# Gated convolution and pooling mixer block with RMS norms and SwiGLU FFN

A Trainium2 kernel in raw Bass for eight cores, and a series of changes to it. Each change is traced through the code, then its result is given.

Each of eight cores handles 2048 tokens in two passes of `TT = 1024`: an RMS norm into the transposed buffer `uT`, convolution and pooling branches, a gated merge with residual into `h1`, then a second norm into `vT`, an FFN and a final norm. `Sched` records one instruction list per engine and maps every tracked SBUF and PSUM operand to 64-byte granules per 32-partition group. For each recorded operation `_deps` finds earlier writers and readers of those granules, and `_waits` adds semaphore waits on their counts, an engine's own count included except on PE. Weights stream through a 21-slot ring loaded from the POOL queue, where `take` asserts that a unit's load is already recorded and `rel` frees slots. The START string orders the first pass's loads (L), statistics (A), scaling (B), PE transposes (T), evictions (E) and first matmuls (G, H).

## The inputs

The reference program's inputs, by name, type and shape, before any split over the cores:

~~~text
x: float32 [4, 4096, 1024]
meta_tokens: float32 [16, 1024]
g_mix: float32 [1, 1024]
w_in: float32 [1, 1024, 5120]
b_gate: float32 [1, 2048]
w_dw: float32 [1, 31, 1024]
b_dw: float32 [1, 1024]
ln_g: float32 [1, 1024]
ln_b: float32 [1, 1024]
w_conv_out: float32 [1, 1024, 1024]
w_pool: float32 [1, 4, 256, 256]
pool_scale: float32 [1, 1024]
w_pool_out: float32 [1, 1024, 1024]
w_o: float32 [1, 1024, 1024]
g_ffn: float32 [1, 1024]
w_ffn_gate: float32 [1, 1024, 2816]
w_ffn_up: float32 [1, 1024, 2816]
w_ffn_down: float32 [1, 2816, 1024]
g_final: float32 [1024]
~~~

## The kernel

This version passes the check below.

~~~python
import numpy as np
import ml_dtypes
import concourse.bass as bass
import concourse.mybir as mybir
from concourse.bass_utils import run_bass_kernel_spmd
F32 = mybir.dt.float32
BF16 = mybir.dt.bfloat16
ALU = mybir.AluOpType
AF = mybir.ActivationFunctionType
D = 1024
KC = 8
SEQ = 4096
BATCH = 4
NMETA = 16
DFF = 2816
NFC = DFF // 128
NCORES = 8
TOK = 2048
TT = 1024
NT = TOK // TT
NB = TT // 512
HALO = 15
EXT = TT + 2 * HALO + 1
REPW = EXT - 3
EXTP = 1056
XROWS = TOK + 2 * HALO + 2
WINS = (2, 4, 8, 16)
RMS_EPS = 1e-6
LN_EPS = 1e-5
GRAN = 64
PSUM_G0 = 10_000_000
RING = 21
UNIT = 1024
PC_BGA, PC_BGB, PC_BDW, PC_LNG, PC_LNB, PC_PSC = 0, 8, 16, 24, 32, 40
PC_COLS = 48
P1_STEPS = ["v0", "v1", "p6", "v2", "p7", "c0", "v3", "c1", "w3", "p4", "v4", "c2", "p5", "v5", "c3", "w2",
            "p2", "v6", "c4", "v7", "c5", "p3", "w1", "p0", "c6", "w0", "p1", "c7"]
P2_STEPS = ["G0", "G1", "P0", "P1", "G2", "P2", "G3", "Y0.0", "Y1.0", "Y2.0", "Y0.1", "Y1.1", "Y2.1", "P3", "Y3.0", "Y3.1"]
for _c in range(4, KC):
    P2_STEPS += [f"G{_c}", f"P{_c}", f"Y{_c}.0", f"Y{_c}.1"]
START = """L3 I4 A0 B0 T0 I4 L4 A1 E0d W1 B1 T1 I4 L5 A2 E1d W1 B2 T2 A3 E2d B3 G00 T3 L6 A4 E3a W1 B4 H00 T4 L7 A5 E4d W1 B5
V00 G10 T5 C0 A6 E5a W1 B6 H10 G01 T6 A7 E6d W1 B7 V10 H01 T7 A8 E7a V01 B8 G11 H11 T8 W2 E8d G02 H02 V11 V02 R0
G12 H12 V12 S0""".split()
def unit_order():
    names = []
    for st in P1_STEPS:
        c = st[1:]
        if st[0] == "v":
            names += [f"val{c}", f"gate{c}"]
        elif st[0] == "p":
            names.append(f"pool{c}")
        elif st[0] == "c":
            names.append(f"cl{c}")
        elif st[0] == "w":
            names += [f"pr{2 * int(c)}", f"pr{2 * int(c) + 1}"]
    for st in P2_STEPS:
        c = st[1:].split(".")[0]
        if st[0] == "G":
            names += [f"gA{c}", f"gB{c}"]
        elif st[0] == "Y" and f"co{c}" not in names:
            names.append(f"co{c}")
    names += [f"wo{k}" for k in range(KC)]
    for f in range(NFC):
        names += [f"fg{f}", f"fu{f}"]
    names += [f"fd{h}_{t}" for h in range(2) for t in range(NFC // 2)]
    return names
UNITS = unit_order()
NU = len(UNITS)
class Prod:
    def __init__(self, sem, inc):
        self.sem = sem
        self.inc = inc
        self.count = 0
class Rec(Prod):
    def __init__(self, name, sem, is_pe=False):
        super().__init__(sem, 1)
        self.name = name
        self.is_pe = is_pe
        self.ops = []
        self.waited = {}
class Sched:
    def __init__(self, nc):
        self.nc = nc
        self.bases = {}
        self.lw = {}
        self.rd = {}
        self.gcache = {}
    def gran(self, ap):
        name = ap.tensor.name
        if name not in self.bases:
            return ()
        key = (name, ap.offset, tuple(ap.ap), str(ap.dtype))
        g = self.gcache.get(key)
        if g is not None:
            return g
        base = self.bases[name]
        esz = mybir.dt.size(ap.dtype)
        dims = [(int(s), int(c)) for (s, c) in list(ap.ap)[1:]]
        if not dims:
            dims = [(1, 1)]
        ls, lc = dims[-1]
        outer = dims[:-1]
        span = ((lc - 1) * abs(ls) + 1) * esz if ls != 0 else esz
        pitch, parts = int(ap.ap[0][0]), int(ap.ap[0][1])
        p0, free = (int(ap.offset) // pitch, int(ap.offset) % pitch) if pitch > 0 else (0, int(ap.offset))
        groups = range(p0 // 32, (p0 + parts - 1) // 32 + 1)
        offs = [free * esz]
        for (s, c) in outer:
            if s == 0 or c == 1:
                continue
            offs = [o + i * s * esz for o in offs for i in range(c)]
        gs = set()
        for o in offs:
            lo = (base + o)
            hi = lo + span
            gs.update(4 * t + q for t in range(lo // GRAN, (hi - 1) // GRAN + 1) for q in groups)
        g = frozenset(gs)
        self.gcache[key] = g
        return g
    def _deps(self, rg, wg, prod, val):
        deps = {}
        def upd(p, v):
            if deps.get(p, 0) < v:
                deps[p] = v
        lw, rd = self.lw, self.rd
        for g in rg:
            w = lw.get(g)
            if w is not None:
                upd(*w)
        for g in wg:
            w = lw.get(g)
            if w is not None:
                upd(*w)
            r = rd.get(g)
            if r:
                for p, v in r.items():
                    upd(p, v)
        for g in rg:
            r = rd.get(g)
            if r is None:
                rd[g] = {prod: val}
            else:
                r[prod] = val
        for g in wg:
            lw[g] = (prod, val)
            rd[g] = None
        return deps
    def _waits(self, rec, deps):
        for p, v in deps.items():
            if p is rec:
                if rec.is_pe:
                    continue
                assert v <= rec.count, "self-dependency on unsignaled op"
            if rec.waited.get(p, 0) >= v:
                continue
            rec.waited[p] = v
            rec.ops.append(("wait", p.sem, v))
    def _sets(self, reads, writes, xr, xw):
        rg = set(xr)
        for a in reads:
            rg.update(self.gran(a))
        wg = set(xw)
        for a in writes:
            wg.update(self.gran(a))
        return rg, wg
    def op(self, rec, fn, reads, writes, signal=True, xr=(), xw=()):
        rg, wg = self._sets(reads, writes, xr, xw)
        deps = self._deps(rg, wg, rec, rec.count + 1)
        self._waits(rec, deps)
        rec.ops.append(("ins", fn, signal))
        if signal:
            rec.count += 1
    def dma(self, rec, dsem, out_ap, in_ap, xr=(), xw=(), val=None):
        rg, wg = self._sets([in_ap], [out_ap], xr, xw)
        if val is None:
            val = dsem.count + 16
        deps = self._deps(rg, wg, dsem, val)
        self._waits(rec, deps)
        rec.ops.append(("dma", out_ap, in_ap, dsem.sem))
        dsem.count += 16
    def wait_prod(self, rec, prod):
        if prod.count > 0 and rec.waited.get(prod, 0) < prod.count:
            rec.waited[prod] = prod.count
            rec.ops.append(("wait", prod.sem, prod.count))
def replay(e, rec):
    for o in rec.ops:
        if o[0] == "wait":
            e.wait_ge(o[1], o[2])
        elif o[0] == "ins":
            r = o[1](e)
            if o[2]:
                r.then_inc(rec.sem, 1)
        else:
            e.dma_start(out=o[1], in_=o[2]).then_inc(o[3], 16)
def build_nc():
    nc = bass.Bass("TRN2", target_bir_lowering=False)
    S = Sched(nc)
    xe = nc.dram_tensor("xe", [XROWS, D], F32, kind="ExternalInput")
    wst = nc.dram_tensor("wst", [NU, 128, UNIT], F32, kind="ExternalInput")
    wp_d = nc.dram_tensor("wpt", [4, 128, 512], F32, kind="ExternalInput")
    pc_d = nc.dram_tensor("pc", [128, PC_COLS], F32, kind="ExternalInput")
    gb_d = nc.dram_tensor("gb", [128, 3 * D], F32, kind="ExternalInput")
    id_d = nc.dram_tensor("ident", [128, 128], BF16, kind="ExternalInput")
    ic_d = nc.dram_tensor("invc", [128, 32], F32, kind="ExternalInput")
    out_d = nc.dram_tensor("out", [TOK, D], F32, kind="ExternalOutput")
    base0 = (nc.sbuf_base + 63) // 64 * 64
    top = nc.sbuf_top
    def alloc_at(name, shape, dt, off):
        t = nc.alloc_sbuf_tensor_at(name, list(shape), dt, offset=off)
        S.bases[t.name] = off
        return t
    class Area:
        def __init__(self, start, end):
            self.cur = start
            self.end = end
        def get(self, name, shape, dt):
            size = int(np.prod(shape[1:])) * mybir.dt.size(dt)
            off = self.cur
            self.cur += (size + 63) // 64 * 64
            assert self.cur <= self.end, (name, self.cur, self.end)
            return alloc_at(name, shape, dt, off)
    fix = Area(base0, top)
    ring = [fix.get(f"wr{i}", [128, UNIT], BF16) for i in range(RING)]
    wpf = fix.get("wpf", [128, KC, D], BF16)
    uT = fix.get("uT", [128, KC, EXTP], BF16)
    gb = fix.get("gb_s", [128, 3, D], F32)
    pc = fix.get("pc_s", [128, PC_COLS], F32)
    ident = fix.get("ident_s", [128, 128], BF16)
    ones = fix.get("ones_s", [128, 128], F32)
    nhalf = fix.get("nhalf_s", [128, 16], F32)
    hsum = fix.get("hsum", [128, 8, 16], F32)
    lnst = fix.get("lnst", [128, 32], F32)
    invc = fix.get("invc_s", [128, 32], F32)
    NST = 12
    stats = fix.get("stats", [128, NST, 16], F32)
    tmp8 = fix.get("tmp8", [128, 16], F32)
    R0 = fix.cur
    NUB = 4
    ff = Area(R0, top)
    h1 = [ff.get(f"h1_{s}", [128, D], F32) for s in range(8)]
    vT = ff.get("vT", [128, KC, TT], BF16)
    f_start = ff.cur
    fT = ff.get("fT", [128, NFC, TT], BF16)
    f_end = ff.cur
    sgf = [ff.get(f"sgf{i}", [128, 512], F32) for i in range(2)]
    s_end = ff.cur
    xt = [ff.get(f"xt{i}", [128, D], F32) for i in range(3)]
    ub_start = ff.cur
    ub = [ff.get(f"ub{i}", [128, D], BF16) for i in range(NUB)]
    sqj = ff.get("sqj", [128, D], BF16)
    m0 = Area(R0, f_start)
    d_sb = m0.get("d_sb", [128, KC, NB, 512], F32)
    m2T = m0.get("m2T", [128, KC, TT], BF16)
    actT = alloc_at("actT", [128, KC, NB, 1024], BF16, R0)
    m1 = Area(f_start, f_end)
    aT = [m1.get(f"aT{i}", [128, EXTP], BF16) for i in range(3)]
    m1d = Area(ub_start, ub_start + NUB * 2048 + 2048)
    rep = [(m1 if i < 2 else m1d).get(f"rep{i}", [128, 4, EXTP], BF16) for i in range(3)]
    wpt = [m1.get(f"wpt{i}", [128, 512], F32) for i in range(2)]
    wps = [m1.get(f"wps{i}", [128, 512], BF16) for i in range(4)]
    s1 = m1.get("s1", [128, EXTP], F32)
    s2 = m1.get("s2", [128, EXTP], F32)
    psb = m1.get("psb", [128, EXTP], F32)
    m1b = Area(f_end, s_end)
    sg = [m1b.get(f"sg{i}", [128, 512], F32) for i in range(2)]
    m1c = Area(s_end, s_end + 12288)
    acc_s = m1c.get("acc_s", [128, NB, 512], F32)
    acc_q = m1c.get("acc_q", [128, NB, 512], F32)
    sq = [m1c.get(f"sq{i}", [128, 512], F32) for i in range(2)]
    m2 = Area(f_start, s_end)
    mergedT = m2.get("mergedT", [128, KC, TT], BF16)
    m2b = Area(ub_start, ub_start + NUB * 2048)
    sgA = [(m2 if i < 6 else m2b).get(f"sgA{i}", [128, 512], F32) for i in range(8)]
    sgB = [(m2 if i < 6 else m2b).get(f"sgB{i}", [128, 512], F32) for i in range(8)]
    tn = [m2.get(f"tn{i}", [128, 512], F32) for i in range(4)]
    psum = []
    for i in range(8):
        t = nc.alloc_psum_tensor(f"ps{i}", [128, 512], F32)
        S.bases[t.name] = PSUM_G0 * GRAN + i * 2048
        psum.append(t)
    psum_bf = [p.bitcast(BF16) for p in psum]
    bank = [0]
    def nb():
        b = bank[0]
        bank[0] = (b + 1) % 8
        return b
    def sem(name):
        return nc.alloc_semaphore(name)
    PE = Rec("pe", sem("s_pe"), is_pe=True)
    ACT = Rec("act", sem("s_act"))
    DVE = Rec("dve", sem("s_dve"))
    POOL = Rec("pool", sem("s_pool"))
    SP = Rec("sp", sem("s_sp"))
    gb_sem = [Prod(sem(f"d_gb{i}"), 16) for i in range(3)]
    tr_sem = [Prod(sem(f"d_tr{i}"), 16) for i in range(2)]
    wpt_sem = [Prod(sem(f"d_wpt{i}"), 16) for i in range(2)]
    cst = [Prod(sem(f"d_cst{i}"), 16) for i in range(3)]
    ring_sem = [Prod(sem(f"d_wr{i}"), 16) for i in range(RING)]
    xt_sem = [Prod(sem(f"d_xt{i}"), 16) for i in range(3)]
    xh_sem = [Prod(sem(f"d_xh{i}"), 16) for i in range(8)]
    out_sem = [Prod(sem(f"d_out{i}"), 16) for i in range(9)]
    rep_sem = [Prod(sem(f"d_rep{i}"), 16) for i in range(3)]
    def pcc(col, c):
        return pc[:, col + c:col + c + 1]
    seq = [n for i in range(NT) for n in range(NU) if i == 0 or not UNITS[n].startswith("pr")]
    wstate = {"next": 0, "li": 0, "freed": 0, "lead": 8}
    def load_next():
        li = wstate["next"]
        n = seq[li]
        S.dma(POOL, ring_sem[li % RING], ring[li % RING][:], wst.ap()[n])
        wstate["next"] = li + 1
    def prefetch(limit=None):
        end = min(len(seq), wstate["freed"] + RING)
        if limit is not None:
            end = min(end, wstate["next"] + limit)
        while wstate["next"] < end:
            load_next()
    def take(name):
        li = wstate["li"]
        assert UNITS[seq[li]] == name, (UNITS[seq[li]], name)
        assert li < wstate["next"], name
        wstate["li"] = li + 1
        return ring[li % RING]
    def rel(k=1):
        wstate["freed"] += k
        room = wstate["li"] + wstate["lead"] - wstate["next"]
        if room > 0:
            prefetch(min(room, k + 1))
    stat_i = [0]
    def stat_slot():
        i = stat_i[0]
        stat_i[0] = (i + 1) % NST
        return stats[:, i, :]
    def mm(out, lhsT, rhs, start, stop, signal):
        S.op(PE, lambda e: e.matmul(out, lhsT=lhsT, rhs=rhs, start=start, stop=stop),
             [lhsT, rhs], [out], signal=signal)
    def mm8(bk, w, rhs_of, n, cc=0):
        for k in range(KC):
            mm(psum[bk][:, 0:n], w[:, k * 128:(k + 1) * 128], rhs_of(k), k == 0, k == KC - 1, k == KC - 1)
    def rms_rstd(src, n):
        st = stat_slot()
        ms, rs, me = st[0:n, 0:1], st[0:n, 1:2], st[0:n, 2:3]
        S.op(ACT, lambda e: e.activation(out=sqj[0:n, :], in_=src, func=AF.Square, scale=1.0 / 32.0, accum_out=ms),
             [src], [sqj[0:n, :], ms])
        S.op(DVE, lambda e: e.tensor_scalar(out=me, in0=ms, scalar1=RMS_EPS, scalar2=None, op0=ALU.add), [ms], [me])
        S.op(POOL, lambda e: e.tensor_tensor(out=rs, in0=me, in1=nhalf[0:n, 0:1], op=ALU.pow), [me, nhalf[0:n, 0:1]], [rs])
        return rs
    def norm_chain(src, n, gidx, q):
        norm_scale(src, n, gidx, q, rms_rstd(src, n))
    def norm_scale(src, n, gidx, q, rs):
        u = ub[q][0:n, :]
        g_ap = gb[0:n, gidx, :]
        S.op(DVE, lambda e: e.scalar_tensor_tensor(out=u, in0=src, scalar=rs, in1=g_ap, op0=ALU.mult, op1=ALU.mult),
             [src, rs, g_ap], [u])
    def transpose_mm(n, q):
        b = nb()
        pb = psum_bf[b]
        idn = ident[0:n, 0:n]
        for k in range(KC):
            o = pb[:, k * 128:k * 128 + n]
            i_ = ub[q][0:n, k * 128:(k + 1) * 128]
            S.op(PE, lambda e, o=o, i_=i_: e.transpose(out=o, in_=i_, identity=idn), [i_, idn], [o],
                 signal=(k == KC - 1))
        return b
    def transpose_evict(n, dstT, col0, b, eng=None):
        pb = psum_bf[b]
        src3 = pb[:].rearrange("p (k c) -> p k c", k=KC)[:, :, 0:n]
        dst3 = dstT[:, :, col0:col0 + n]
        if eng is DVE:
            S.op(DVE, lambda e: e.tensor_copy(out=dst3, in_=src3), [src3], [dst3])
        else:
            S.op(ACT, lambda e: e.activation(out=dst3, in_=src3, func=AF.Copy), [src3], [dst3])
    def xbar_transpose(rec, dsem, out_ap, in_ap):
        rg, wg = S._sets([in_ap], [out_ap], (), ())
        S._waits(rec, S._deps(rg, wg, dsem, dsem.count + 16))
        dsem.count += 16
        rec.ops.append(("ins", lambda e: e.dma_start_transpose(out_ap, in_ap).then_inc(dsem.sem, 16), False))
    def norm_transpose(n, dstT, col0, q, eng=None):
        transpose_evict(n, dstT, col0, transpose_mm(n, q), eng)
    SUBS = [(r, min(128, EXT - r)) for r in range(0, EXT, 128)]
    xbuf = {}
    def s0_load(i, idx):
        r, n = SUBS[idx]
        row0 = i * TT + r
        if i == 0 and idx < 8:
            buf, sm = h1[idx], xh_sem[idx]
        else:
            buf, sm = xt[idx % 3], xt_sem[idx % 3]
        xbuf[(i, idx)] = buf
        n = (n + 15) // 16 * 16
        S.dma(SP, sm, buf[0:n, :], xe.ap()[row0:row0 + n, :])
    def s0_chain(i, idx):
        r, n = SUBS[idx]
        n = (n + 15) // 16 * 16
        norm_chain(xbuf[(i, idx)][0:n, :], n, 0, idx % NUB)
    def s0_transpose(i, idx):
        r, n = SUBS[idx]
        n = (n + 15) // 16 * 16
        xbar_transpose(SP, tr_sem[idx % 2], uT[:, :, r:r + n], ub[idx % NUB][0:n, :])
    COLS = [(0, 352), (352, 352), (704, 351)]
    vg_w = {}
    def half_mm(c, bi, w):
        if c not in vg_w:
            vg_w[c] = (take(f"val{c}"), take(f"gate{c}"))
        c0, n = COLS[bi]
        bk = nb()
        mm8(bk, vg_w[c][w], lambda k: uT[:, k, c0:c0 + n], n)
        return bk
    def vg_mm(c, bi):
        if bi == 0:
            vg_w.pop(c, None)
        bg = half_mm(c, bi, 1)
        return half_mm(c, bi, 0), bg
    def vg_evict(c, bi, banks):
        bv, bg = banks
        c0, n = COLS[bi]
        sgo = sg[bi % 2][:, 0:n]
        pgi, pvi = psum[bg][:, 0:n], psum[bv][:, 0:n]
        ao = aT[c % 3][:, c0:c0 + n]
        S.op(ACT, lambda e: e.activation(out=sgo, in_=pgi, func=AF.Tanh, scale=0.5), [pgi], [sgo])
        S.op(DVE, lambda e: e.scalar_tensor_tensor(out=ao, in0=sgo, scalar=1.0, in1=pvi, op0=ALU.add, op1=ALU.mult),
             [pvi, sgo], [ao])
    def vg_block(c, bi):
        vg_evict(c, bi, vg_mm(c, bi))
    def im2col(c):
        st = c % 3
        tot = rep_sem[st].count + 16 * 16
        for s_ in range(4):
            for j in range(4):
                o = rep[st][32 * s_:32 * s_ + 32, j, 0:REPW]
                i_ = aT[c % 3][32 * j:32 * j + 32, s_:s_ + REPW]
                S.dma(SP, rep_sem[st], o, i_, val=tot)
    def vg_done(c):
        rel(2)
        im2col(c)
    def conv(c):
        st = c % 3
        bia = pcc(PC_BDW, c)
        cl = take(f"cl{c}")
        for b in range(NB):
            bc = nb()
            for q in range(8):
                for j in range(4):
                    o = psum[bc][32 * j:32 * j + 32, :]
                    lt = cl[:, (j * 8 + q) * 32:(j * 8 + q + 1) * 32]
                    r_ = rep[st][:, j, b * 512 + 4 * q:b * 512 + 4 * q + 512]
                    S.op(PE, lambda e, o=o, lt=lt, r_=r_, q=q, j=j: e.matmul(
                        o, lhsT=lt, rhs=r_, start=(q == 0), stop=(q == 7), tile_position=(0, 32 * j)),
                        [lt, r_], [o], signal=(q == 7 and j == 3))
            dso, pci = d_sb[:, c, b, :], psum[bc][:]
            S.op(ACT, lambda e, dso=dso, pci=pci: e.activation(out=dso, in_=pci, func=AF.Identity, bias=bia, scale=0.5),
                 [pci, bia], [dso])
            sqo = acc_q[:, b, :] if c == 0 else sq[b][:]
            S.op(ACT, lambda e, dso=dso, sqo=sqo: e.activation(out=sqo, in_=dso, func=AF.Square), [dso], [sqo])
            if c > 0:
                a_s, a_q = acc_s[:, b, :], acc_q[:, b, :]
                p_s = d_sb[:, 0, b, :] if c == 1 else a_s
                S.op(DVE, lambda e, a_s=a_s, p_s=p_s, dso=dso: e.tensor_tensor(out=a_s, in0=p_s, in1=dso, op=ALU.add),
                     [p_s, dso], [a_s])
                S.op(DVE, lambda e, a_q=a_q, sqo=sqo: e.tensor_tensor(out=a_q, in0=a_q, in1=sqo, op=ALU.add),
                     [a_q, sqo], [a_q])
        rel(1)
    def poolcols(i, c):
        wp = take(f"pool{c}")
        for (c0, n) in COLS:
            bp = nb()
            mm8(bp, wp, lambda k: uT[:, k, c0:c0 + n], n)
            po, pi_ = psb[:, c0:c0 + n], psum[bp][:, 0:n]
            S.op(ACT, lambda e, po=po, pi_=pi_: e.activation(out=po, in_=pi_, func=AF.Copy), [pi_], [po])
        rel(1)
        g = c // 2
        w = WINS[g]
        srcb, width = psb, EXT
        step, tgl = 1, 0
        while step < w:
            dstb = (s1, s2)[tgl]
            nw = width - step
            a0, a1, do = srcb[:, 0:nw], srcb[:, step:step + nw], dstb[:, 0:nw]
            S.op(DVE, lambda e, do=do, a0=a0, a1=a1: e.tensor_tensor(out=do, in0=a0, in1=a1, op=ALU.add), [a0, a1], [do])
            srcb, width = dstb, nw
            step *= 2
            tgl ^= 1
        off = HALO - w // 2
        Sw, pm = srcb[:, off:off + TT], psb[:, HALO:HALO + TT]
        mo = m2T[:, c, :]
        S.op(DVE, lambda e: e.scalar_tensor_tensor(out=mo, in0=Sw, scalar=1.0 / w, in1=pm, op0=ALU.mult, op1=ALU.subtract),
             [Sw, pm], [mo])
        if i == NT - 1:
            Sw8 = srcb[:, off + TT - 8:off + TT]
            ic8 = invc[:, g * 8:(g + 1) * 8]
            p8 = psb[:, HALO + TT - 8:HALO + TT]
            t8 = tmp8[:, 0:8]
            mo8 = m2T[:, c, TT - 8:TT]
            S.op(DVE, lambda e: e.tensor_tensor(out=t8, in0=Sw8, in1=ic8, op=ALU.mult), [Sw8, ic8], [t8])
            S.op(DVE, lambda e: e.tensor_tensor(out=mo8, in0=t8, in1=p8, op=ALU.subtract), [t8, p8], [mo8])
    def wp_load(g):
        S.dma(SP, wpt_sem[g % 2], wpt[g % 2][:], wp_d.ap()[g])
    def wp_scale(g):
        for k in range(2):
            so, si, sc = wps[g][:, k * 256:(k + 1) * 256], wpt[g % 2][:, k * 256:(k + 1) * 256], pcc(PC_PSC, 2 * g + k)
            S.op(DVE, lambda e, so=so, si=si, sc=sc: e.tensor_scalar(out=so, in0=si, scalar1=sc, scalar2=None, op0=ALU.mult),
                 [si, sc], [so])
    def wpool(g):
        rows = [take(f"pr{2 * g + k}") for k in range(2)]
        for cc in range(2):
            for h in range(2):
                bw = nb()
                for k in range(2):
                    mm(psum[bw][:], wps[g][:, k * 256 + cc * 128:k * 256 + cc * 128 + 128],
                       rows[k][:, h * 512:(h + 1) * 512], k == 0, k == 1, k == 1)
                wo_, wi = wpf[:, 2 * g + cc, h * 512:(h + 1) * 512], psum[bw][:]
                S.op(ACT, lambda e, wo_=wo_, wi=wi: e.activation(out=wo_, in_=wi, func=AF.Copy), [wi], [wo_])
        rel(2)
    def ln_sums(b):
        bk = nb()
        for w, acc in ((0, acc_s), (1, acc_q)):
            for j in range(4):
                o = psum[bk][:, w * 4 + j:w * 4 + j + 1]
                mm(o, acc[:, b, j * 128:j * 128 + 128], ones[:, 0:1], True, True, w == 1 and j == 3)
        mean4, msq4, rstd4 = (lnst[:, b * 16 + 4 * k:b * 16 + 4 * k + 4] for k in range(3))
        ps4, pq4 = psum[bk][:, 0:4], psum[bk][:, 4:8]
        S.op(DVE, lambda e: e.tensor_scalar(out=mean4, in0=ps4, scalar1=1.0 / D, scalar2=None, op0=ALU.mult), [ps4], [mean4])
        S.op(DVE, lambda e: e.tensor_tensor(out=msq4, in0=mean4, in1=mean4, op=ALU.mult), [mean4], [msq4])
        S.op(DVE, lambda e: e.scalar_tensor_tensor(out=msq4, in0=pq4, scalar=1.0 / D, in1=msq4, op0=ALU.mult, op1=ALU.subtract),
             [pq4, msq4], [msq4])
        S.op(DVE, lambda e: e.tensor_scalar(out=msq4, in0=msq4, scalar1=LN_EPS, scalar2=None, op0=ALU.add), [msq4], [msq4])
        S.op(POOL, lambda e: e.tensor_tensor(out=rstd4, in0=msq4, in1=nhalf[:, 0:4], op=ALU.pow), [msq4, nhalf[:]], [rstd4])
    def ln_spread(b, w):
        src = lnst[:, b * 16 + 8 * w:b * 16 + 8 * w + 4]
        dg = tn[w * 2 + b][:]
        o3 = dg.rearrange("p (j t) -> p j t", j=4)
        i0 = ident[:].unsqueeze(1).to_broadcast([128, 4, 128])
        i1 = src.unsqueeze(2).to_broadcast([128, 4, 128])
        S.op(DVE, lambda e: e.tensor_tensor(out=o3, in0=i0, in1=i1, op=ALU.mult), [ident[:], src], [dg])
    def ln_bcast(b, w):
        bm = nb()
        dg = tn[w * 2 + b][:]
        mm(psum[bm][:], ones[:], dg, True, True, True)
        dst, pmi = (acc_s, acc_q)[w][:, b, :], psum[bm][:]
        S.op(ACT, lambda e: e.activation(out=dst, in_=pmi, func=AF.Copy), [pmi], [dst])
    ti = [0]
    lnq = []
    def ln_chunk(c, b):
        mean, rstd = acc_s[:, b, :], acc_q[:, b, :]
        t = tn[ti[0] % 4][:]
        ti[0] += 1
        dso, ao = d_sb[:, c, b, :], actT[:, c, b, 0:512]
        lg, lb = pcc(PC_LNG, c), pcc(PC_LNB, c)
        S.op(DVE, lambda e: e.tensor_tensor(out=t, in0=dso, in1=mean, op=ALU.subtract), [dso, mean], [t])
        S.op(DVE, lambda e: e.tensor_tensor(out=t, in0=t, in1=rstd, op=ALU.mult), [t, rstd], [t])
        S.op(ACT, lambda e: e.activation(out=ao, in_=t, func=AF.Silu, bias=lb, scale=lg), [t, lg, lb], [ao])
    def ln_step():
        if lnq:
            c, b = lnq.pop(0)
            ln_chunk(c, b)
    ln_plan = {
        (0, 0): (lambda: ln_sums(0),),
        (0, 1): (lambda: ln_sums(1),),
        (0, 2): (lambda: ln_spread(0, 0), lambda: ln_spread(0, 1)),
        (0, 3): (lambda: ln_bcast(0, 0), lambda: ln_spread(1, 0), lambda: ln_spread(1, 1)),
        (1, 0): (lambda: ln_bcast(0, 1), lambda: lnq.extend((k, 0) for k in range(KC))),
        (1, 1): (lambda: ln_bcast(1, 0),),
        (1, 2): (lambda: ln_bcast(1, 1), lambda: lnq.extend((k, 1) for k in range(KC))),
    }
    def gates(c):
        wa, wb = take(f"gA{c}"), take(f"gB{c}")
        g = 0
        for b in range(NB):
            c0 = HALO + b * 512
            for w, dst, col in ((wa, sgA, PC_BGA), (wb, sgB, PC_BGB)):
                bk = nb()
                mm8(bk, w, lambda k: uT[:, k, c0:c0 + 512], 512)
                o, p_, bia = dst[(c % 4) * 2 + b][:], psum[bk][:], pcc(col, c)
                S.op(ACT, lambda e, o=o, p_=p_, bia=bia: e.activation(out=o, in_=p_, func=AF.Tanh, bias=bia, scale=0.5),
                     [p_, bia], [o])
                for fn in ln_plan.get((c, g), ()):
                    fn()
                ln_step()
                g += 1
        rel(2)
    def pool_out(c):
        for b in range(NB):
            bk = nb()
            for k in range(KC):
                mm(psum[bk][:], wpf[:, k, c * 128:(c + 1) * 128], m2T[:, k, b * 512:(b + 1) * 512], k == 0, k == KC - 1, k == KC - 1)
            t, p_ = sgB[(c % 4) * 2 + b][:], psum[bk][:]
            S.op(DVE, lambda e, t=t, p_=p_: e.scalar_tensor_tensor(out=t, in0=t, scalar=1.0, in1=p_, op0=ALU.add, op1=ALU.mult),
                 [p_, t], [t])
            ln_step()
    co_w = {}
    def conv_out(c, b):
        if b == 0:
            co_w[c] = take(f"co{c}")
        w = co_w[c]
        bk = nb()
        mm8(bk, w, lambda k: actT[:, k, b, 0:512], 512)
        ta, tb, p_ = sgA[(c % 4) * 2 + b][:], sgB[(c % 4) * 2 + b][:], psum[bk][:]
        mo = mergedT[:, c, b * 512:(b + 1) * 512]
        S.op(DVE, lambda e: e.scalar_tensor_tensor(out=ta, in0=ta, scalar=1.0, in1=p_, op0=ALU.add, op1=ALU.mult), [ta, p_], [ta])
        S.op(DVE, lambda e: e.tensor_tensor(out=mo, in0=ta, in1=tb, op=ALU.add), [ta, tb], [mo])
        ln_step()
    def xres_load(i, s):
        r0 = i * TT + HALO + s * 128
        S.dma(SP, xt_sem[s % 3], xt[s % 3][:], xe.ap()[r0:r0 + 128, :])
    def wo_tile(i, s, wos):
        for h in range(2):
            bo = nb()
            for k in range(KC):
                mm(psum[bo][:], mergedT[:, k, s * 128:(s + 1) * 128], wos[k][:, h * 512:(h + 1) * 512],
                   k == 0, k == KC - 1, k == KC - 1 or (h == 1 and s == 7))
            ho, xi, poi = h1[s][:, h * 512:(h + 1) * 512], xt[s % 3][:, h * 512:(h + 1) * 512], psum[bo][:]
            S.op(DVE, lambda e, ho=ho, xi=xi, poi=poi: e.scalar_tensor_tensor(out=ho, in0=poi, scalar=0.5, in1=xi,
                                                                              op0=ALU.mult, op1=ALU.add), [poi, xi], [ho])
        if s + 3 < 8:
            xres_load(i, s + 3)
    ff_w = {}
    fi = [0]
    def ffn(f, b):
        if b == 0:
            ff_w[f] = (take(f"fg{f}"), take(f"fu{f}"))
        wg, wu = ff_w[f]
        bg, bu = nb(), nb()
        mm8(bg, wg, lambda k: vT[:, k, b * 512:(b + 1) * 512], 512)
        mm8(bu, wu, lambda k: vT[:, k, b * 512:(b + 1) * 512], 512)
        so, pgi, pui = sgf[fi[0] % 2][:], psum[bg][:], psum[bu][:]
        fi[0] += 1
        fo = fT[:, f, b * 512:(b + 1) * 512]
        S.op(ACT, lambda e: e.activation(out=so, in_=pgi, func=AF.Silu), [pgi], [so])
        S.op(DVE, lambda e: e.tensor_tensor(out=fo, in0=pui, in1=so, op=ALU.mult), [pui, so], [fo])
        if b == NB - 1:
            rel(2)
    def down(i, h):
        wd = []
        for s in range(8):
            bd = nb()
            for jf in range(NFC):
                t, j = jf // 2, jf % 2
                if s == 0 and j == 0:
                    wd.append(take(f"fd{h}_{t}"))
                last_use = s == 7 and j == 1
                mm(psum[bd][:], fT[:, jf, s * 128:(s + 1) * 128], wd[t][:, j * 512:(j + 1) * 512],
                   jf == 0, jf == NFC - 1, jf == NFC - 1 or last_use)
                if last_use and h == 0:
                    rel(1)
            ho, pdi = h1[s][:, h * 512:(h + 1) * 512], psum[bd][:]
            S.op(DVE, lambda e, ho=ho, pdi=pdi: e.tensor_tensor(out=ho, in0=pdi, in1=ho, op=ALU.add), [pdi, ho], [ho])
            sh = hsum[:, s, h:h + 1]
            S.op(ACT, lambda e, ho=ho, sh=sh: e.activation(out=sqj[:, 0:512], in_=ho, func=AF.Square, scale=1.0 / 32.0,
                                                           accum_out=sh), [ho], [sqj[:, 0:512], sh])
            if h == 1:
                st = stat_slot()
                me, rs = st[:, 0:1], st[:, 1:2]
                s0_, s1_ = hsum[:, s, 0:1], hsum[:, s, 1:2]
                S.op(DVE, lambda e, me=me, s0_=s0_, s1_=s1_: e.scalar_tensor_tensor(
                    out=me, in0=s0_, scalar=RMS_EPS, in1=s1_, op0=ALU.add, op1=ALU.add), [s0_, s1_], [me])
                S.op(POOL, lambda e, me=me, rs=rs: e.tensor_tensor(out=rs, in0=me, in1=nhalf[:, 0:1], op=ALU.pow),
                     [me, nhalf[:, 0:1]], [rs])
                r0 = i * TT + s * 128
                parts = 2 if (s == 7 and i == NT - 1) else 1
                w_ = D // parts
                for p_ in range(parts):
                    hs, gf = h1[s][:, p_ * w_:(p_ + 1) * w_], gb[:, 2, p_ * w_:(p_ + 1) * w_]
                    S.op(DVE, lambda e, hs=hs, rs=rs, gf=gf: e.scalar_tensor_tensor(out=hs, in0=hs, scalar=rs, in1=gf,
                                                                                    op0=ALU.mult, op1=ALU.mult), [hs, rs, gf], [hs])
                    S.dma((ACT, SP)[p_], (out_sem[s], out_sem[8])[p_], out_d.ap()[r0:r0 + 128, p_ * w_:(p_ + 1) * w_], hs)
        if h == 1:
            rel(NFC // 2)
    def run_p1(i, steps):
        for st in steps:
            k = int(st[1:])
            if st[0] == "v":
                for bi in range(3):
                    vg_block(k, bi)
                vg_done(k)
            elif st[0] == "p":
                poolcols(i, k)
            elif st[0] == "c":
                conv(k)
            elif i == 0:
                wpool(k)
    zt = alloc_at("zt", [128, 512], BF16, f_start)
    grow = alloc_at("grow", [1, D], F32, f_start + 1024)
    g_sem = Prod(sem("d_grow"), 16)
    S.dma(SP, g_sem, grow[:], gb_d.ap()[0:1, 0:D])
    s0_load(0, 0)
    S.dma(SP, cst[0], ident[:], id_d.ap())
    s0_load(0, 1)
    s0_load(0, 2)
    s0_load(0, 8)
    S.op(POOL, lambda e: e.memset(zt[:], 0.0), [], [zt[:]])
    S.op(POOL, lambda e: e.memset(nhalf[:], -0.5), [], [nhalf[:]])
    S.op(POOL, lambda e: e.memset(ones[:], 1.0), [], [ones[:]])
    warm_i, warm_o = nhalf[:, 0:1], stats[:, 0, 3:4]
    S.op(ACT, lambda e: e.activation(out=warm_o, in_=warm_i, func=AF.Silu), [warm_i], [warm_o])
    S.wait_prod(POOL, xh_sem[0])
    prefetch(2)
    def idle_mm(k):
        b_ = nb()
        for j in range(k):
            mm(psum[b_][:], zt[:, 0:128], zt[:], True, True, j == k - 1)
    idle_mm(4)
    for h in range(2):
        b_ = nb()
        g_i, g_p, g_o = grow[:, h * 512:(h + 1) * 512], psum[b_][:], gb[:, 0, h * 512:(h + 1) * 512]
        mm(g_p, ones[0:1, :], g_i, True, True, True)
        S.op(DVE, lambda e, g_o=g_o, g_p=g_p: e.tensor_copy(out=g_o, in_=g_p), [g_p], [g_o])
    rs0 = {}
    def row_a(k):
        r, n = SUBS[k]
        rs0[k] = rms_rstd(xbuf[(0, k)][0:n, :], n)
    def row_b(k):
        r, n = SUBS[k]
        norm_scale(xbuf[(0, k)][0:n, :], n, 0, k % NUB, rs0[k])
    tb = {}
    def row_t(k):
        tb[k] = transpose_mm(SUBS[k][1], k % NUB)
    def row_e(k, eng):
        r, n = SUBS[k]
        transpose_evict(n, uT, r, tb[k], eng)
    vb = {}
    for st in START:
        k = int(st[1])
        if st[0] == "L":
            S.wait_prod(SP, xh_sem[k - 3])
            s0_load(0, k)
        elif st[0] == "C":
            S.dma(SP, cst[1], pc[:], pc_d.ap())
            wp_load(3)
            wp_load(2)
        elif st[0] == "S":
            wp_scale(3)
            wp_scale(2)
            wp_load(1)
            wp_load(0)
        elif st[0] == "W":
            prefetch(k)
        elif st[0] == "G":
            vb[st] = half_mm(k, int(st[2]), 1)
        elif st[0] == "H":
            vb[st] = half_mm(k, int(st[2]), 0)
        elif st[0] == "V":
            vg_evict(k, int(st[2]), (vb["H" + st[1:]], vb["G" + st[1:]]))
        elif st[0] == "I":
            idle_mm(int(st[1:]))
        elif st[0] == "R":
            im2col(k)
        elif st[0] == "E":
            row_e(k, DVE if st[2] == "d" else ACT)
        else:
            {"A": row_a, "B": row_b, "T": row_t}[st[0]](k)
    for i in range(NT):
        if i == 0:
            rel(2)
            im2col(1)
            rel(2)
        else:
            run_p1(i, P1_STEPS[:2])
        for st in P1_STEPS[2:]:
            run_p1(i, [st])
            if i == 0 and st == "c0":
                wp_scale(1)
                wp_scale(0)
            if i == 0 and st == "c3":
                wstate["lead"] = RING
        if i == 0:
            S.dma(SP, cst[2], invc[:], ic_d.ap())
            S.dma(SP, gb_sem[1], gb[:, 1, :], gb_d.ap()[:, D:2 * D])
            S.dma(SP, gb_sem[2], gb[:, 2, :], gb_d.ap()[:, 2 * D:3 * D])
        if i == 0:
            hb = pc[:, PC_BGA:PC_BGA + 16]
            S.op(DVE, lambda e: e.tensor_scalar(out=hb, in0=hb, scalar1=0.5, scalar2=None, op0=ALU.mult), [hb], [hb])
        for st in P2_STEPS:
            c = int(st[1])
            if st[0] == "G":
                gates(c)
            elif st[0] == "P":
                pool_out(c)
            else:
                conv_out(c, int(st[3]))
                if st[3] == "1":
                    rel(1)
            if st == "Y2.1":
                for s in range(3):
                    xres_load(i, s)
        assert not lnq
        wos = [take(f"wo{k}") for k in range(KC)]
        prs = None
        for s in range(8):
            wo_tile(i, s, wos)
            if s >= 1:
                norm_scale(h1[s - 1][:], 128, 1, (s - 1) % NUB, prs)
            prs = rms_rstd(h1[s][:], 128)
            if s >= 2:
                norm_transpose(128, vT, (s - 2) * 128, (s - 2) % NUB)
        norm_scale(h1[7][:], 128, 1, 7 % NUB, prs)
        rel(8)
        ffn(0, 0)
        norm_transpose(128, vT, 6 * 128, 6 % NUB)
        ffn(1, 0)
        norm_transpose(128, vT, 7 * 128, 7 % NUB)
        ffn(2, 0)
        ffn(0, 1)
        ffn(1, 1)
        ffn(2, 1)
        nxt = i + 1 < NT
        if nxt:
            s0_load(i + 1, 0)
            s0_load(i + 1, 1)
            s0_load(i + 1, 2)
            s0_chain(i + 1, 0)
        for f in range(3, NFC):
            ffn(f, 0)
            ffn(f, 1)
            idx = (f - 3) // 2
            if nxt and f % 2 == 0 and idx < 9:
                if idx + 1 < 9:
                    s0_chain(i + 1, idx + 1)
                s0_transpose(i + 1, idx)
                if idx + 3 < 9:
                    s0_load(i + 1, idx + 3)
        down(i, 0)
        down(i, 1)
    for q in range(9):
        S.wait_prod(ACT, out_sem[q])
    with nc.Block() as block:
        @block.tensor
        def _(e):
            replay(e, PE)
        @block.scalar
        def _(e):
            replay(e, ACT)
        @block.vector
        def _(e):
            replay(e, DVE)
        @block.gpsimd
        def _(e):
            replay(e, POOL)
        @block.sync
        def _(e):
            replay(e, SP)
    return nc
def _weight_units(inputs):
    f32 = np.float32
    def sl(w, c0):
        return np.asarray(w, f32)[0][:, c0:c0 + 128].reshape(KC, 128, 128).transpose(1, 0, 2).reshape(128, UNIT)
    where = {"val": ("w_in", 0), "gate": ("w_in", D), "pool": ("w_in", 2 * D), "gA": ("w_in", 3 * D), "gB": ("w_in", 4 * D),
             "co": ("w_conv_out", 0), "fg": ("w_ffn_gate", 0), "fu": ("w_ffn_up", 0)}
    wst = np.zeros((NU, 128, UNIT), f32)
    wdw = np.asarray(inputs["w_dw"], f32)[0]
    wpad = np.concatenate([wdw, np.zeros((1, D), f32)], 0).reshape(8, 4, KC, 4, 32)
    for n, name in enumerate(UNITS):
        key = name.rstrip("0123456789")
        if name.startswith("fd"):
            h, t = (int(v) for v in name[2:].split("_"))
            rows = np.asarray(inputs["w_ffn_down"], f32)[0][256 * t:256 * t + 256, 512 * h:512 * h + 512]
            wst[n] = rows.reshape(2, 128, 512).transpose(1, 0, 2).reshape(128, UNIT)
            continue
        idx = int(name[len(key):])
        if key == "cl":
            blk = wpad[:, :, idx]
            for s_ in range(4):
                for ch in range(32):
                    wst[n].reshape(128, 4, 8, 32)[32 * s_ + ch, :, :, ch] = blk[:, s_, :, ch].T
        elif key == "pr":
            wst[n] = np.asarray(inputs["w_pool_out"], f32)[0][128 * idx:128 * idx + 128]
        elif key == "wo":
            wst[n] = np.asarray(inputs["w_o"], f32)[0][128 * idx:128 * idx + 128]
        else:
            w, c0 = where[key]
            wst[n] = sl(inputs[w], c0 + 128 * idx)
    return wst
def _host_inputs(inputs):
    f32 = np.float32
    x = np.asarray(inputs["x"], f32)
    meta = np.asarray(inputs["meta_tokens"], f32)
    def fm(v):
        return np.ascontiguousarray(np.asarray(v, f32).reshape(KC, 128).T)
    pc = np.zeros((128, PC_COLS), f32)
    bg = np.asarray(inputs["b_gate"], f32)[0]
    pc[:, PC_BGA:PC_BGA + 8] = fm(bg[:D])
    pc[:, PC_BGB:PC_BGB + 8] = fm(bg[D:])
    pc[:, PC_BDW:PC_BDW + 8] = fm(inputs["b_dw"][0])
    pc[:, PC_LNG:PC_LNG + 8] = fm(inputs["ln_g"][0])
    pc[:, PC_LNB:PC_LNB + 8] = fm(inputs["ln_b"][0])
    pc[:, PC_PSC:PC_PSC + 8] = fm(inputs["pool_scale"][0])
    gb = np.stack([np.asarray(inputs["g_mix"], f32)[0], np.asarray(inputs["g_ffn"], f32)[0],
                   np.asarray(inputs["g_final"], f32)], 0).reshape(1, 3 * D)
    gb = np.ascontiguousarray(np.broadcast_to(gb, (128, 3 * D)))
    ident = np.eye(128, dtype=ml_dtypes.bfloat16)
    T = SEQ + NMETA
    wpt = np.asarray(inputs["w_pool"], f32)[0].transpose(0, 2, 1).reshape(4, 2, 128, 256).transpose(0, 2, 1, 3).reshape(4, 128, 512)
    shared = {"wst": _weight_units(inputs), "wpt": np.ascontiguousarray(wpt), "pc": pc, "gb": gb, "ident": ident,}
    maps = []
    for core in range(NCORES):
        b, half = core // 2, core % 2
        xe = np.zeros((XROWS, D), f32)
        if half == 0:
            xe[0:HALO] = meta[NMETA - HALO:NMETA]
            xe[HALO:] = x[b, 0:TOK + HALO + 2]
        else:
            xe[0:HALO + TOK] = x[b, TOK - HALO:SEQ]
        invc = np.zeros((128, 32), f32)
        for g, w in enumerate(WINS):
            left = w // 2
            right = w - 1 - left
            for jj in range(8):
                if half == 0:
                    cnt = w
                else:
                    t = T - 8 + jj
                    cnt = min(t + right + 1, T) - max(t - left, 0)
                invc[:, g * 8 + jj] = 1.0 / cnt
        m = dict(shared)
        m["xe"] = xe
        m["invc"] = invc
        maps.append(m)
    return maps
_NC_CACHE = {}
def kernel(**inputs):
    maps = _host_inputs(inputs)
    if "nc" not in _NC_CACHE:
        _NC_CACHE["nc"] = build_nc()
    nc = _NC_CACHE["nc"]
    res = run_bass_kernel_spmd(nc, maps, core_ids=list(range(NCORES)))
    out = np.empty((BATCH, SEQ, D), np.float32)
    for core in range(NCORES):
        b, half = core // 2, core % 2
        out[b, half * TOK:(half + 1) * TOK] = res.results[core]["out"]
    return out
~~~

## The check

Each version is built for the chip and then run in the instruction-level simulator with its race detector on. The run must end, and the outputs must be finite and agree with the reference within bounds. A version can fail by a data race (a PSUM bank conflict among them), a semaphore race, a deadlock, NaN or inf, wrong values, a read of memory that it has not written, or a refusal by the build. The simulator fills memory that was never written with NaN and refuses most reads of bytes that still belong to an earlier tile.

## Change 1, to the kernel above

This one passes the check and is taken as given; some later changes start from it.

~~~diff
--- before.py
+++ after.py
@@ -717,6 +717,18 @@
     def row_e(k, eng):
         r, n = SUBS[k]
         transpose_evict(n, uT, r, tb[k], eng)
+    idle_mm(2)
+    gbp = []
+    for h in range(2):
+        b_ = nb()
+        g_i, g_p = grow[:, h * 512:(h + 1) * 512], psum[b_][:]
+        mm(g_p, ones[0:1, :], g_i, True, True, True)
+        gbp.append(g_p)
+    for h in range(2):
+        g_p, g_o = gbp[h], gb[:, 0, h * 512:(h + 1) * 512]
+        S.op(DVE, lambda e, g_o=g_o, g_p=g_p: e.tensor_copy(out=g_o, in_=g_p), [g_p], [g_o])
+        if h == 0:
+            row_a(0)
     vb = {}
     for st in START:
         k = int(st[1])
~~~

## Change 2, on top of change 1

~~~diff
--- before.py
+++ after.py
@@ -38,8 +38,8 @@
 P2_STEPS = ["G0", "G1", "P0", "P1", "G2", "P2", "G3", "Y0.0", "Y1.0", "Y2.0", "Y0.1", "Y1.1", "Y2.1", "P3", "Y3.0", "Y3.1"]
 for _c in range(4, KC):
     P2_STEPS += [f"G{_c}", f"P{_c}", f"Y{_c}.0", f"Y{_c}.1"]
-START = """L3 I4 A0 B0 T0 I4 L4 A1 E0d W1 B1 T1 I4 L5 A2 E1d W1 B2 T2 A3 E2d B3 G00 T3 L6 A4 E3a W1 B4 H00 T4 L7 A5 E4d W1 B5
-V00 G10 T5 C0 A6 E5a W1 B6 H10 G01 T6 A7 E6d W1 B7 V10 H01 T7 A8 E7a V01 B8 G11 H11 T8 W2 E8d G02 H02 V11 V02 R0
+START = """L3 B0 T0 I4 L4 A1 E0d B1 T1 I4 L5 A2 E1d B2 T2 A3 E2d B3 G00 T3 L6 A4 E3a W1 B4 H00 T4 L7 A5 E4d W1 B5
+V00 T5 C0 A6 E5a B6 G01 T6 A7 E6d W1 B7 H01 T7 A8 E7a V01 W1 B8 G10 T8 W2 H10 E8d G02 H02 V10 G11 H11 V02 R0 V11
 G12 H12 V12 S0""".split()
 def unit_order():
     names = []
@@ -323,6 +323,8 @@
         return ring[li % RING]
     def rel(k=1):
         wstate["freed"] += k
+        if wstate["lead"] < RING:
+            S._waits(POOL, {PE: PE.count})
         room = wstate["li"] + wstate["lead"] - wstate["next"]
         if room > 0:
             prefetch(min(room, k + 1))
@@ -613,6 +615,8 @@
                                                                               op0=ALU.mult, op1=ALU.add), [poi, xi], [ho])
         if s + 3 < 8:
             xres_load(i, s + 3)
+    def v_transpose(s):
+        xbar_transpose(SP, tr_sem[s % 2], vT[:, :, s * 128:(s + 1) * 128], ub[s % NUB][:])
     ff_w = {}
     fi = [0]
     def ffn(f, b):
@@ -698,12 +702,6 @@
         b_ = nb()
         for j in range(k):
             mm(psum[b_][:], zt[:, 0:128], zt[:], True, True, j == k - 1)
-    idle_mm(4)
-    for h in range(2):
-        b_ = nb()
-        g_i, g_p, g_o = grow[:, h * 512:(h + 1) * 512], psum[b_][:], gb[:, 0, h * 512:(h + 1) * 512]
-        mm(g_p, ones[0:1, :], g_i, True, True, True)
-        S.op(DVE, lambda e, g_o=g_o, g_p=g_p: e.tensor_copy(out=g_o, in_=g_p), [g_p], [g_o])
     rs0 = {}
     def row_a(k):
         r, n = SUBS[k]
@@ -802,14 +800,13 @@
             if s >= 1:
                 norm_scale(h1[s - 1][:], 128, 1, (s - 1) % NUB, prs)
             prs = rms_rstd(h1[s][:], 128)
-            if s >= 2:
-                norm_transpose(128, vT, (s - 2) * 128, (s - 2) % NUB)
+            if s >= 1:
+                v_transpose(s - 1)
         norm_scale(h1[7][:], 128, 1, 7 % NUB, prs)
+        v_transpose(7)
         rel(8)
         ffn(0, 0)
-        norm_transpose(128, vT, 6 * 128, 6 % NUB)
         ffn(1, 0)
-        norm_transpose(128, vT, 7 * 128, 7 % NUB)
         ffn(2, 0)
         ffn(0, 1)
         ffn(1, 1)
~~~

This change drops the first `gb` broadcast, reorders START, makes `rel` wait on `PE`, and fills `vT` by DMA transposes on `tr_sem[s % 2]`. Two things are to be checked: whether every `half_mm` in START follows the evictions of all `uT` columns it reads, and whether each wait on a `tr_sem` value can be met only by the transposes it stands for.

`COLS` splits `uT` at 352 and 704, and each `row_e` writes 128 columns, except E8, which writes 31. Block 0 needs E0 to E2, and `G00` follows `E2d`. Block 1 ends at column 703 and needs E5, which writes 640 to 767; `G01` follows `E5a`. Block 2 needs E8, and `G02` follows `E8d`. Every `half_mm` finds its columns written.

In the first pass `v_transpose` puts blocks 0, 2, 4 and 6 on `tr_sem[0]`, recorded at 16, 32, 48 and 64. `ffn(0, 0)` reads `vT[:, k, 0:512]`, blocks 0 to 3, so PE waits for `d_tr0 >= 32`, meaning blocks 0 and 2.

SP issues block 4 once `norm_scale` has refilled `ub[0]`, which waits for `d_tr0 >= 16`, recorded for block 0's transpose. Block 2 reads `ub[2]`, which DVE first awaits before block 6's scaling, so blocks 2 and 4 can be in flight together. The Trainium skill's "DMA: Bandwidth & Descriptors" says DMA completion is not FIFO per issuing engine and asks for one semaphore per in-flight slot. Blocks 0 and 4 alone give 32, and PE then reads columns 256 to 383 before block 2 lands.

Verdict: it fails with a semaphore race.

Result: the version failed with a semaphore race.

~~~text
SemaphoreRace: PE (I-2293) waits for semaphore $108 d_tr0 >= 32, which can be met by SP (I-10598) (incremented it to 16), SP (I-10608) (incremented it to 32) and also by SP (I-10598) (incremented it to 16), SP (I-10616) (incremented it to 48): on hardware the wait may pass after either.
~~~

## Change 3, on top of change 1

~~~diff
--- before.py
+++ after.py
@@ -38,8 +38,8 @@
 P2_STEPS = ["G0", "G1", "P0", "P1", "G2", "P2", "G3", "Y0.0", "Y1.0", "Y2.0", "Y0.1", "Y1.1", "Y2.1", "P3", "Y3.0", "Y3.1"]
 for _c in range(4, KC):
     P2_STEPS += [f"G{_c}", f"P{_c}", f"Y{_c}.0", f"Y{_c}.1"]
-START = """L3 I4 A0 B0 T0 I4 L4 A1 E0d W1 B1 T1 I4 L5 A2 E1d W1 B2 T2 A3 E2d B3 G00 T3 L6 A4 E3a W1 B4 H00 T4 L7 A5 E4d W1 B5
-V00 G10 T5 C0 A6 E5a W1 B6 H10 G01 T6 A7 E6d W1 B7 V10 H01 T7 A8 E7a V01 B8 G11 H11 T8 W2 E8d G02 H02 V11 V02 R0
+START = """L3 B0 T0 I4 L4 A1 E0d B1 T1 I4 L5 A2 E1d B2 T2 L6 A3 B3 E2d T3 A4 W1 G00 E3d L7 A5 W1 B4 T4 H00 A6 E4a B5 T5
+V00 C0 G01 A7 W1 E5d B6 T6 H01 A8 W1 E6a B7 T7 V01 G10 E7d B8 T8 W2 H10 E8d G02 H02 V10 G11 H11 V02 R0 V11
 G12 H12 V12 S0""".split()
 def unit_order():
     names = []
@@ -292,7 +292,7 @@
     POOL = Rec("pool", sem("s_pool"))
     SP = Rec("sp", sem("s_sp"))
     gb_sem = [Prod(sem(f"d_gb{i}"), 16) for i in range(3)]
-    tr_sem = [Prod(sem(f"d_tr{i}"), 16) for i in range(2)]
+    tr_sem = [Prod(sem(f"d_tr{i}"), 16) for i in range(17)]
     wpt_sem = [Prod(sem(f"d_wpt{i}"), 16) for i in range(2)]
     cst = [Prod(sem(f"d_cst{i}"), 16) for i in range(3)]
     ring_sem = [Prod(sem(f"d_wr{i}"), 16) for i in range(RING)]
@@ -323,6 +323,8 @@
         return ring[li % RING]
     def rel(k=1):
         wstate["freed"] += k
+        if wstate["lead"] < RING:
+            S._waits(POOL, {PE: PE.count})
         room = wstate["li"] + wstate["lead"] - wstate["next"]
         if room > 0:
             prefetch(min(room, k + 1))
@@ -396,7 +398,7 @@
     def s0_transpose(i, idx):
         r, n = SUBS[idx]
         n = (n + 15) // 16 * 16
-        xbar_transpose(SP, tr_sem[idx % 2], uT[:, :, r:r + n], ub[idx % NUB][0:n, :])
+        xbar_transpose(SP, tr_sem[idx], uT[:, :, r:r + n], ub[idx % NUB][0:n, :])
     COLS = [(0, 352), (352, 352), (704, 351)]
     vg_w = {}
     def half_mm(c, bi, w):
@@ -613,6 +615,8 @@
                                                                               op0=ALU.mult, op1=ALU.add), [poi, xi], [ho])
         if s + 3 < 8:
             xres_load(i, s + 3)
+    def v_transpose(s):
+        xbar_transpose(SP, tr_sem[9 + s], vT[:, :, s * 128:(s + 1) * 128], ub[s % NUB][:])
     ff_w = {}
     fi = [0]
     def ffn(f, b):
@@ -698,12 +702,6 @@
         b_ = nb()
         for j in range(k):
             mm(psum[b_][:], zt[:, 0:128], zt[:], True, True, j == k - 1)
-    idle_mm(4)
-    for h in range(2):
-        b_ = nb()
-        g_i, g_p, g_o = grow[:, h * 512:(h + 1) * 512], psum[b_][:], gb[:, 0, h * 512:(h + 1) * 512]
-        mm(g_p, ones[0:1, :], g_i, True, True, True)
-        S.op(DVE, lambda e, g_o=g_o, g_p=g_p: e.tensor_copy(out=g_o, in_=g_p), [g_p], [g_o])
     rs0 = {}
     def row_a(k):
         r, n = SUBS[k]
@@ -802,8 +800,8 @@
             if s >= 1:
                 norm_scale(h1[s - 1][:], 128, 1, (s - 1) % NUB, prs)
             prs = rms_rstd(h1[s][:], 128)
-            if s >= 2:
-                norm_transpose(128, vT, (s - 2) * 128, (s - 2) % NUB)
+            if 1 <= s <= 6:
+                v_transpose(s - 1)
         norm_scale(h1[7][:], 128, 1, 7 % NUB, prs)
         rel(8)
         ffn(0, 0)
~~~

This change drops the first `gb` broadcast, reorders START, makes `rel` wait on `PE`, and moves six `vT` blocks to DMA transposes with their own `tr_sem` entries. Two things are to be checked: whether each `tr_sem` entry has at most one transpose in flight, and whether every `half_mm` in START follows the `row_e` steps that write all `uT` columns it reads.

`tr_sem` has 17 entries. `s0_transpose` uses entries 0 to 8, one call each, since only the second pass is filled this way. `v_transpose` runs for blocks 0 to 5 on entries 9 to 14, once per pass. The first pass's matmuls wait for 16 on those entries, and `m2T`, which shares `vT`'s bytes, is written and read before the next pass transposes. No entry ever has two transposes in flight.

`G00` follows `E2d`, so block 0, columns 0 to 351, is written. Block 1 is `(352, 352)`, columns 352 to 703. E4 writes 512 to 639, and E5 writes 640 to 767. START now reads `V00 C0 G01 A7 W1 E5d`, so `G01` is recorded before `E5d`.

At that point `lw` has no entry for columns 640 to 703 of any chunk, so `_deps` gives PE no wait for them. It also records PE as their reader, which makes `E5d` wait for `G01`. `uT` has its own space in `fix`, and nothing else has written these 64 columns in the first pass. `G01` reads `uT` bytes that were never written.

Verdict: it reads memory that it has not written, or goes out of bounds.

Result: the version read memory that it had not written, or went out of bounds.

~~~text
RuntimeError: Attempt to read data for sbuf tensor uT_65 (id: 28) accessed memory that's partially uninitialized
~~~

## Change 4, on top of change 1

~~~diff
--- before.py
+++ after.py
@@ -292,7 +292,7 @@
     POOL = Rec("pool", sem("s_pool"))
     SP = Rec("sp", sem("s_sp"))
     gb_sem = [Prod(sem(f"d_gb{i}"), 16) for i in range(3)]
-    tr_sem = [Prod(sem(f"d_tr{i}"), 16) for i in range(2)]
+    tr_sem = [Prod(sem(f"d_tr{i}"), 16) for i in range(17)]
     wpt_sem = [Prod(sem(f"d_wpt{i}"), 16) for i in range(2)]
     cst = [Prod(sem(f"d_cst{i}"), 16) for i in range(3)]
     ring_sem = [Prod(sem(f"d_wr{i}"), 16) for i in range(RING)]
@@ -323,6 +323,8 @@
         return ring[li % RING]
     def rel(k=1):
         wstate["freed"] += k
+        if wstate["lead"] < RING:
+            S._waits(POOL, {PE: PE.count})
         room = wstate["li"] + wstate["lead"] - wstate["next"]
         if room > 0:
             prefetch(min(room, k + 1))
@@ -396,7 +398,7 @@
     def s0_transpose(i, idx):
         r, n = SUBS[idx]
         n = (n + 15) // 16 * 16
-        xbar_transpose(SP, tr_sem[idx % 2], uT[:, :, r:r + n], ub[idx % NUB][0:n, :])
+        xbar_transpose(SP, tr_sem[idx], uT[:, :, r:r + n], ub[idx % NUB][0:n, :])
     COLS = [(0, 352), (352, 352), (704, 351)]
     vg_w = {}
     def half_mm(c, bi, w):
@@ -613,6 +615,8 @@
                                                                               op0=ALU.mult, op1=ALU.add), [poi, xi], [ho])
         if s + 3 < 8:
             xres_load(i, s + 3)
+    def v_transpose(s):
+        xbar_transpose(SP, tr_sem[9 + s], vT[:, :, s * 128:(s + 1) * 128], ub[s % NUB][:])
     ff_w = {}
     fi = [0]
     def ffn(f, b):
@@ -698,12 +702,6 @@
         b_ = nb()
         for j in range(k):
             mm(psum[b_][:], zt[:, 0:128], zt[:], True, True, j == k - 1)
-    idle_mm(4)
-    for h in range(2):
-        b_ = nb()
-        g_i, g_p, g_o = grow[:, h * 512:(h + 1) * 512], psum[b_][:], gb[:, 0, h * 512:(h + 1) * 512]
-        mm(g_p, ones[0:1, :], g_i, True, True, True)
-        S.op(DVE, lambda e, g_o=g_o, g_p=g_p: e.tensor_copy(out=g_o, in_=g_p), [g_p], [g_o])
     rs0 = {}
     def row_a(k):
         r, n = SUBS[k]
~~~

This change drops the first `gb` broadcast, gives each `s0_transpose` its own `tr_sem` entry, makes `rel` wait on `PE`, and defines `v_transpose` without calling it. Two things are to be checked: whether `gb[:, 0, :]` is fully written before the first `norm_scale` reads it, and whether `PE` can reach the count `POOL` awaits in `rel` without any weight load queued behind that wait.

The remaining broadcast runs before START: two matmuls of `ones[0:1, :]` with the halves of `grow` go to banks 1 and 2, and two DVE copies fill `gb[:, 0, 0:512]` and `gb[:, 0, 512:1024]`. `row_a(0)` stands between the copies, but both are recorded before B0, the first `norm_scale`. That operation lists all 1024 columns of `g_ap` as a read, so it waits on DVE's own count for both copies. The gains are complete there.

While `lead` is below `RING`, `rel` now makes POOL wait for `PE.count`, the signals recorded so far. `take` asserts `li < wstate["next"]`, so each counted matmul's weight load already stands earlier in POOL's list. At the first `rel(2)` after START, four units are taken, 0 to 3, and ten are loaded: `prefetch(2)`, six `W1` and one `W2`. Loads 10 and 11 go behind the wait, and no counted matmul reads them.

PE's other inputs come from operations recorded earlier, whose waits point to still earlier ones. `vg_done` likewise calls `rel(2)` before `im2col(c)`, so `conv(c)` is not yet counted. PE reaches the count and POOL goes on.

Verdict: it passes the check.

Result: the version passed the check.

## Change 5, on top of change 4

~~~diff
--- before.py
+++ after.py
@@ -38,8 +38,8 @@
 P2_STEPS = ["G0", "G1", "P0", "P1", "G2", "P2", "G3", "Y0.0", "Y1.0", "Y2.0", "Y0.1", "Y1.1", "Y2.1", "P3", "Y3.0", "Y3.1"]
 for _c in range(4, KC):
     P2_STEPS += [f"G{_c}", f"P{_c}", f"Y{_c}.0", f"Y{_c}.1"]
-START = """L3 I4 A0 B0 T0 I4 L4 A1 E0d W1 B1 T1 I4 L5 A2 E1d W1 B2 T2 A3 E2d B3 G00 T3 L6 A4 E3a W1 B4 H00 T4 L7 A5 E4d W1 B5
-V00 G10 T5 C0 A6 E5a W1 B6 H10 G01 T6 A7 E6d W1 B7 V10 H01 T7 A8 E7a V01 B8 G11 H11 T8 W2 E8d G02 H02 V11 V02 R0
+START = """L3 B0 T0 I4 L4 A1 E0d B1 T1 I4 L5 A2 E1d B2 T2 A3 E2d B3 G00 T3 L6 A4 E3a W1 B4 H00 T4 L7 A5 E4d W1 B5
+V00 T5 C0 A6 E5a B6 G01 T6 A7 E6d W1 B7 H01 T7 A8 E7a V01 W1 B8 G10 T8 W2 H10 E8d G02 H02 V10 G11 H11 V02 R0 V11
 G12 H12 V12 S0""".split()
 def unit_order():
     names = []
@@ -616,7 +616,7 @@
         if s + 3 < 8:
             xres_load(i, s + 3)
     def v_transpose(s):
-        xbar_transpose(SP, tr_sem[9 + s], vT[:, :, s * 128:(s + 1) * 128], ub[s % NUB][:])
+        xbar_transpose(SP, tr_sem[s % 2], vT[:, :, s * 128:(s + 1) * 128], ub[s % NUB][:])
     ff_w = {}
     fi = [0]
     def ffn(f, b):
@@ -800,14 +800,13 @@
             if s >= 1:
                 norm_scale(h1[s - 1][:], 128, 1, (s - 1) % NUB, prs)
             prs = rms_rstd(h1[s][:], 128)
-            if s >= 2:
-                norm_transpose(128, vT, (s - 2) * 128, (s - 2) % NUB)
+            if s >= 1:
+                v_transpose(s - 1)
         norm_scale(h1[7][:], 128, 1, 7 % NUB, prs)
+        v_transpose(7)
         rel(8)
         ffn(0, 0)
-        norm_transpose(128, vT, 6 * 128, 6 % NUB)
         ffn(1, 0)
-        norm_transpose(128, vT, 7 * 128, 7 % NUB)
         ffn(2, 0)
         ffn(0, 1)
         ffn(1, 1)
~~~

This change reorders START, dropping A0 and some loads, and fills all of `vT` by DMA transposes on `tr_sem[s % 2]` in place of `norm_transpose`. Two things are to be checked: whether a wait on `tr_sem[0]` or `tr_sem[1]` can pass only once the transpose it stands for has landed, and whether every `half_mm` in START follows the evictions of all `uT` columns it reads.

`s0_transpose` keeps one entry per `idx`, but `v_transpose` now alternates between `tr_sem[0]` and `tr_sem[1]`. In the first pass blocks 0, 2, 4 and 6 of `vT` carry the values 16, 32, 48 and 64 on entry 0. `ffn(0, 0)` reads columns 0 to 511, so PE's wait is `d_tr0 >= 32`, standing for blocks 0 and 2.

All eight transposes are recorded on SP before `ffn(0, 0)`. Block 4 waits for `norm_scale` into `ub[0]`, and that waits for `d_tr0 >= 16`, recorded for block 0's transpose and not block 2's; DVE first awaits the reader of `ub[2]` before block 6's scaling. With blocks 2 and 4 both in flight, the Trainium skill's "DMA: Bandwidth & Descriptors" gives no completion order between them. Block 0's 16 and block 4's 16 make 32 while block 2 is still landing. PE passes and reads columns 256 to 383 of `vT` too early.

In START, `G00` and `G10` follow `E2d`, `G01` and `G11` follow `E5a`, `G02` and `G12` follow `E8d`. Those evictions cover columns up to 383, 767 and 1054, so this place holds; the shared semaphore breaks the version.

Verdict: it fails with a semaphore race.

Result: the version failed with a semaphore race.

~~~text
SemaphoreRace: PE (I-2293) waits for semaphore $108 d_tr0 >= 32, which can be met by SP (I-10601) (incremented it to 16), SP (I-10611) (incremented it to 32) and also by SP (I-10601) (incremented it to 16), SP (I-10619) (incremented it to 48): on hardware the wait may pass after either.
~~~
